# A change to a kernel

A Trainium2 kernel in Tile. Each change is traced through the code before it is run; then its result is given, and at the end why.

## The inputs

From the reference program:

~~~python
D_MODEL = 1024
BATCH = 1
SEQ = 1024
DEPTH = 1
CHUNK = 64
Q_BLOCK = 128
SB_WIDTH = D_MODEL // 2
SB_HEAD_DIM = 64
SB_HEADS = SB_WIDTH // SB_HEAD_DIM
ML_WIDTH = D_MODEL - SB_WIDTH
ML_HEADS = 4
ML_HEAD_DIM = ML_WIDTH // ML_HEADS
MIX_WIDTH = SB_WIDTH + ML_WIDTH
CONV_WIDTH = 4
IN_SIZES = (SB_WIDTH, SB_WIDTH, SB_WIDTH, 2 * ML_WIDTH, ML_WIDTH, ML_WIDTH, ML_HEADS, ML_HEADS)
IN_WIDTH = 3 * SB_WIDTH + 4 * ML_WIDTH + 2 * ML_HEADS
PEER_HEADS = 8
PEER_NKEYS = 128
PEER_EXPERTS = PEER_NKEYS * PEER_NKEYS
PEER_TOPK = 16
PEER_QDIM = 256
PEER_HALF = PEER_QDIM // 2
PEER_TOKEN_BLOCK = 128
N_MOD = 6
EPS = 1e-6
kernel_name = "hybrid_stickbreak_mlstm_peer_adaln"
_drawn_inputs = setup_inputs
def setup_inputs(seed: int = 0) -> dict:
    key = jax.random.key(seed)
    ks = jax.random.split(key, 20)
    nrm = jax.random.normal
    D = D_MODEL
    return {
        "x": nrm(ks[0], (BATCH, SEQ, D), jnp.float32),
        "c": nrm(ks[1], (BATCH, D), jnp.float32),
        "w_ada": nrm(ks[2], (DEPTH, D, N_MOD * D), jnp.float32) * (0.5 * D ** -0.5),
        "b_ada": nrm(ks[3], (DEPTH, N_MOD * D), jnp.float32) * 0.02,
        "g_norm1": 1.0 + 0.02 * nrm(ks[4], (DEPTH, D), jnp.float32),
        "w_in": nrm(ks[5], (DEPTH, D, IN_WIDTH), jnp.float32) * D ** -0.5,
        "b_igate": 0.1 * nrm(ks[6], (DEPTH, ML_HEADS), jnp.float32),
        "b_fgate": 3.0 + 3.0 * jax.random.uniform(ks[7], (DEPTH, ML_HEADS), jnp.float32),
        "conv_w": nrm(ks[8], (DEPTH, CONV_WIDTH, 2 * ML_WIDTH), jnp.float32) * CONV_WIDTH ** -0.5,
        "g_q_sb": 1.0 + 0.02 * nrm(ks[9], (DEPTH, SB_HEAD_DIM), jnp.float32),
        "g_k_sb": 1.0 + 0.02 * nrm(ks[10], (DEPTH, SB_HEAD_DIM), jnp.float32),
        "g_out_sb": 1.0 + 0.02 * nrm(ks[11], (DEPTH, SB_HEADS, SB_HEAD_DIM), jnp.float32),
        "g_out_ml": 1.0 + 0.02 * nrm(ks[12], (DEPTH, ML_HEADS, ML_HEAD_DIM), jnp.float32),
        "w_out": nrm(ks[13], (DEPTH, MIX_WIDTH, D), jnp.float32) * MIX_WIDTH ** -0.5,
        "g_norm2": 1.0 + 0.02 * nrm(ks[14], (DEPTH, D), jnp.float32),
        "w_q_peer": nrm(ks[15], (DEPTH, D, PEER_HEADS * PEER_QDIM), jnp.float32) * D ** -0.5,
        "sub_keys": nrm(ks[16], (DEPTH, PEER_HEADS, 2, PEER_NKEYS, PEER_HALF), jnp.float32) * PEER_HALF ** -0.5,
        "expert_u": nrm(ks[17], (DEPTH, PEER_EXPERTS, D), jnp.float32) * D ** -0.5,
        "expert_v": nrm(ks[18], (DEPTH, PEER_EXPERTS, D), jnp.float32),
    }
def setup_inputs(seed=0):
    import zlib
    import numpy as np
    out = dict(_drawn_inputs(seed))
    spreads = {}
    factors = {'g_norm1': 4.454,
     'b_igate': 200.0,
     'g_q_sb': 7.626,
     'g_k_sb': 7.393,
     'g_out_sb': 50.415,
     'g_out_ml': 81.545,
     'g_norm2': 15.128}
    for name, (base, spread) in spreads.items():
        noise = np.random.default_rng([zlib.crc32(name.encode()), seed]).standard_normal(out[name].shape)
        drawn = base * np.exp(spread * noise) if base else spread * noise
        out[name] = __import__('jax').numpy.asarray(drawn.astype(out[name].dtype))
    for name, factor in factors.items():
        out[name] = (out[name] * factor).astype(out[name].dtype)
    return out
~~~

## The kernel

This version passes the check below. Parts that the changes do not touch are left out, as marked.

~~~python
from contextlib import ExitStack
from itertools import islice
import concourse.bass as bass
import concourse.tile as tile
from concourse import mybir
from concourse.masks import make_identity
F32 = mybir.dt.float32
F32R = mybir.dt.float32r
BF16 = mybir.dt.bfloat16
I32 = mybir.dt.int32
U32 = mybir.dt.uint32
AF = mybir.ActivationFunctionType
ALU = mybir.AluOpType
AX = mybir.AxisListType
P = 128
S = 1024
D = 1024
# ... lines 18 to 34 stand in the diff
EPS = 1e-6
NEG = -1e30
NSEL = 128
CNT = [16, 8, 5, 4, 3, 2, 2, 2] + [1] * 8
START = [sum(CNT[:r]) for r in range(17)]
NCAND = START[16]
def woven(*parts):
    live = [[g, 0, n] for g, n in parts]
    while live:
        x = min(live, key=lambda x: x[1] / x[2])
        step = next(x[0], live)
        if step is live:
            live.remove(x)
        else:
            x[1] += step or 1
            yield step
def weave(*parts):
    run(woven(*parts))
def chain(*gs):
    for g in gs:
        yield from g
# ... lines 56 to 61 stand in the diff
class Kernel:
    def __init__(self, ctx, tc, a, outs, dbg=None):
        self.ctx, self.tc, self.nc, self.a, self.outs, self.dbg = ctx, tc, tc.nc, a, outs, dbg
    def split(self, src, hi, lo, hi_eng="s", lo_eng="v"):
        nc = self.nc
        if hi_eng == "s":
            nc.scalar.copy(hi, src)
        else:
            nc.vector.tensor_copy(hi, src)
        e = nc.vector if lo_eng == "v" else nc.gpsimd
        e.tensor_sub(lo, src, hi.bitcast(F32))
    def mm3(self, out, sh, sl, mh, ml, start, stop, skip=False):
        mm = self.nc.tensor.matmul
        mm(out, sh, mh, start=start, stop=False, skip_group_check=skip)
        mm(out, sh, ml, start=False, stop=False, skip_group_check=skip)
        mm(out, sl, mh, start=False, stop=stop, skip_group_check=skip)
    def dump(self, name, ap, sl=None):
        if self.dbg and name in self.dbg:
            dst = self.dbg[name]
            self.nc.sync.dma_start(dst if sl is None else dst[sl], ap)
# ... lines 82 to 105 left out
        self.mean64 = c.tile([P, P], F32, name="mean64")
# ... lines 107 to 131 left out
        self.mean1024 = c.tile([P, P], F32, name="mean1024")
        nc.gpsimd.memset(self.mean1024, 1.0 / D)
        self.mod = c.tile([P, 48], F32, name="mod")
        self.mod_q = c.tile([P, 2, 48], F32, name="mod_q")
        self.scol = c.tile([P, KB], F32, name="scol")
        self.scol2 = c.tile([P, KB], F32, name="scol2")
# ... lines 138 to 161 left out
        nc.scalar.activation(t, t, AF.Ln, bias=1.0)
# ... lines 163 to 168 left out
    def rsqrt_wide(self, ms, tag, n=H, pool=None):
        nc, w = self.nc, pool or self.wk
        y = w.tile([P, H], F32, tag="rw_y", name=f"rwy{tag}", bufs=2)[:, :n]
        nc.scalar.activation(y, ms, AF.Ln, bias=self.eps[:, 0:1])
        nc.scalar.activation(y, y, AF.Exp, scale=-0.5)
        t = w.tile([P, H], F32, tag="rw_t", name=f"rwt{tag}", bufs=1)[:, :n]
        nc.scalar.activation(t, y, AF.Square)
        nc.vector.scalar_tensor_tensor(out=t, in0=ms, scalar=self.eps[:, 0:1], in1=t, op0=ALU.add, op1=ALU.mult)
        nc.vector.tensor_scalar(out=t, in0=t, scalar1=-0.5, scalar2=1.5, op0=ALU.mult, op1=ALU.add)
        nc.vector.tensor_mul(y, y, t)
        return y
    def weights(self, src, name, pool=None):
        w = pool or self.wp
        wh = w.tile([P, KB, 128], F32R, tag="wh", name=f"wh{name}", bufs=2)
        wl = w.tile([P, KB, 128], F32R, tag="wl", name=f"wl{name}", bufs=2)
        for q in range(4):
            ks = slice(2 * q, 2 * q + 2)
            wf = w.tile([P, 2, 128], F32, tag="wf", name=f"wf{name}_{q}", bufs=3)
            self.nc.sync.dma_start(wf, src[:, ks])
            self.split(wf, wh[:, ks], wl[:, ks], "s", "g")
        return wh, wl
    def start(self, hp, st):
        nc, a, pp = self.nc, self.a, self.pp
        xs = st.tile([P, KB, S], F32, tag="xs", name="xs")
        self.hh = hp.tile([P, KB, S], F32R, tag="hh", name="hh")
        self.hl = hp.tile([P, KB, S], F32R, tag="hl", name="hl")
# ... lines 195 to 199 left out
                sq = st.tile([P, H], F32, tag="sq", name=f"sqx{f}_{k}", bufs=3)
# ... lines 201 to 222 left out
    def shifted(self, u, shift, hi, lo):
        nc = self.nc
        nc.scalar.activation(hi, u, AF.Identity, bias=shift)
        nc.vector.scalar_tensor_tensor(out=lo, in0=u, scalar=shift, in1=hi.bitcast(F32), op0=ALU.add,
                                       op1=ALU.subtract)
    def feat(self, nb, name, pool=None, tag="mm"):
        wh, wl = self.weights(self.a["w_in"][nb], name, pool)
        for f in range(2):
            fs = slice(f * H, f * H + H)
            ps = self.pp.tile([P, H], F32, tag=tag, name=f"ip{name}_{f}")
            for k in range(KB):
                self.mm3(ps, wh[:, k], wl[:, k], self.hh[:, k, fs], self.hl[:, k, fs], k == 0, k == KB - 1)
# ... lines 235 to 250 stand in the diff
        for isk in (1, 0):
            qk = self.parts("qk"[isk], f"s{p}")
            for f, ps in self.feat(isk * 4 + p, f"{'qk'[isk]}{p}", tag="mm" if p else "Cy"[isk]):
                nm = f"{'qk'[isk]}{p}_{f}"
                sq = w.tile([P, H], F32, tag="sq", name=f"sq{nm}", bufs=1)
                nc.scalar.activation(sq, ps, AF.Square)
                q = w.tile([P, H], F32, tag="kst", name=f"n{nm}", bufs=4)
                nc.scalar.copy(q, ps)
                ms = pp.tile([P, H], F32, tag="mm" if p else "z", name=f"ms{nm}")
# ... lines 260 to 269 left out
    def proj_v(self, nb, name, v, dst):
        nc, w = self.nc, self.wk
        for f, ps in self.feat(nb, name):
            t = w.tile([P, H], F32, tag="kst", name=f"{name}_{f}", bufs=4)
            nc.scalar.copy(t, ps)
            tp = self.pp.tile([P, H], F32, tag="mm", name=f"t{name}_{f}")
            for i in range(4):
                sl = slice(i * P, (i + 1) * P)
                nc.tensor.transpose(tp[:, sl], t[:, sl], self.ident)
# ... lines 279 to 287 stand in the diff
        kv = []
        for isk in (1, 0):
            b = 4 * isk + h
            tail = None
            hi, lo = self.parts("qk"[isk], f"m{h}")
# ... lines 293 to 302 left out
                ca = w.tile([P, H], F32, tag="kst", name=f"cacc{b}_{f}", bufs=4)
# ... lines 304 to 307 left out
                t = w.tile([P, H], F32, tag="kst", name=f"csig{b}_{f}", bufs=4)
# ... lines 309 to 316 left out
        for f, ps in self.feat(24 + h, f"o{h}"):
            o = w.tile([P, H], F32, tag="kst", name=f"o{h}_{f}", bufs=4)
            t = w.tile([P, H], F32, tag="kst", name=f"osig{h}_{f}", bufs=4)
# ... lines 320 to 324 left out
        for f, ps in self.feat(28, "g", pool):
            self.nc.scalar.activation(self.graw[:, f * H : f * H + H], ps[0:36], AF.Identity, bias=self.bif[0:36, 0:1])
    def gates(self):
        nc, w, pp, c = self.nc, self.wk, self.pp, self.cp
        sel = w.tile([4, 4, P], F32, tag="sq", name="sel", bufs=1)
# ... lines 330 to 368 left out
        self.bias = {}
        for T in range(1, NT):
            B = c.tile([P, T, 4], F32, name=f"B{T}")
            pt = tot[:, T - 1]
            if T > 1:
                nc.vector.tensor_tensor(out=B[:, 0 : T - 1], in0=self.bias[T - 1],
                                        in1=pt.unsqueeze(1).to_broadcast([P, T - 1, 4]), op=ALU.add)
            nc.vector.tensor_add(B[:, T - 1], self.ucol[:, T - 1], pt)
            self.bias[T] = B
# ... lines 378 to 384 stand in the diff
        n = width - off
        diag, first, last = j * P >= t0, j == nb - 1, j == 0
        z = [pp.tile([P, H], F32, tag="z", name=f"z{nm}_{e}")[:, :n] for e in range(2)]
        ts = slice(q0 + off, q0 + width)
# ... lines 389 to 402 left out
        nc.scalar.activation(L, L, AF.Ln, bias=1.0)
# ... lines 404 to 407 left out
        mm(Cl, self.tri_r, Lh, start=first, stop=False, skip_group_check=True)
        mm(Cl, self.tri_r, Ll, start=False, stop=True, skip_group_check=True)
        W = new("W", 2)
        nc.vector.tensor_sub(W, zs, Cl)
        if not last:
            mm(Cl, self.cot_r, Lh, start=False, stop=False, skip_group_check=True)
            mm(Cl, self.cot_r, Ll, start=False, stop=True, skip_group_check=True)
# ... lines 415 to 478 stand in the diff
        nc.sync.dma_start(raw, src)
        hi, lo = [w.tile([P, n], F32R, tag=f"q{x}{tag}", name=f"q{x}r{nm}", bufs=2) for x in "hl"]
        self.split(raw, hi, lo, "s", "g")
        return hi, lo
    def stream(self, src, nm, tag):
        nc, w = self.nc, self.ak
        got = {}
        def get(j):
            if j not in got:
                raw = w.tile([P, 2, P], F32, tag="kvr", name=f"kvr{nm}_{j}", bufs=3)
                nc.sync.dma_start(raw, src[:, j])
                got[j] = [w.tile([P, 2, P], F32R, tag=f"k{x}{tag}", name=f"kv{x}{nm}_{j}", bufs=2) for x in "hl"]
                self.split(raw, *got[j], "s", "g")
            hi, lo = got[j]
            return [(hi[:, x], lo[:, x]) for x in range(2)]
# ... lines 494 to 514 stand in the diff
        for j in range(nb):
            off = max(0, j * P - t0)
            live = slice(off, n)
            (kjh, kjl), (vjh, vjl) = kv(j)
# ... lines 519 to 547 left out
        nc.vector.tensor_mul(y, N, d)
        sq = w.tile([P, H], F32, tag="sq", name=f"sqm{nmh}", bufs=1)[:, :n]
        nc.scalar.activation(sq, y, AF.Square)
        ms = pp.tile([P, H], F32, tag="z", name=f"ms{nmh}")[:, :n]
# ... lines 552 to 681 stand in the diff
        ixf = new("ixf", 2, 16)
        v.tensor_copy(ixf, tix)
        i1, i2 = ixf[:, :, 0], ixf[:, :, 1]
        cand = new("cand", NCAND)
# ... lines 686 to 695 left out
        bp = new("bp", 16, dt=U32)
# ... lines 697 to 703 left out
        pos = new("pos", 16, dt=BF16)
# ... lines 705 to 715 left out
        st = new("st", 16, dt=I32)
        v.tensor_single_scalar(st, xi, 63, op=ALU.bitwise_and)
        stf = X
        v.tensor_copy(stf, st)
        e1 = new("e1", 16)
        v.tensor_sub(e1, xs, stf)
# ... lines 722 to 734 stand in the diff
        v.tensor_reduce(out=sm, in_=g, axis=AX.X, op=ALU.add)
        v.reciprocal(sm, sm)
        v.tensor_tensor(out=g, in0=g, in1=sm.to_broadcast([P, nt, 16]), op=ALU.mult)
    def lookup(self, pos, row, op, val, out, nm, w):
# ... lines 739 to 741 left out
        v.tensor_tensor(out=hit, in0=pos.unsqueeze(2).to_broadcast(bc),
                        in1=self.rows[:, row].unsqueeze(1).to_broadcast(bc), op=op)
        big = w.tile(bc, F32, tag="big", name=f"big{nm}_{row}", bufs=1)
        nc.gpsimd.tensor_tensor(out=big, in0=hit, in1=val.unsqueeze(3).to_broadcast(bc), op=ALU.mult)
# ... lines 746 to 786 stand in the diff
        nc.vector.tensor_copy(i1, tp[:, 0:P])
        i2g = wb.tile([P, 2, P], F32, tag="wi2", name=f"wi2_{T}")
# ... lines 789 to 795 stand in the diff
                nm = f"{T}_{hf}_{q}"
                o1 = wb.tile([P, P, 4], BF16, tag="wo1", name=f"wo1_{nm}", bufs=4)
                nc.vector.tensor_tensor(out=o1, in0=self.iota_b, in1=i1[:, ts].unsqueeze(1).to_broadcast([P, P, 4]),
                                        op=ALU.is_equal)
                o2 = wb.tile([P, 4, P], F32, tag="wo2", name=f"wo2_{nm}", bufs=4)
                if q % 8 in ACT_HOT:
                    for t in range(4):
                        nc.scalar.activation(o2[:, t], self.iota, AF.Abs, bias=i2n[:, ts.start + t : ts.start + t + 1])
                    nc.scalar.activation(o2, o2, AF.Relu, scale=-1.0, bias=1.0)
                else:
                    nc.vector.tensor_tensor(out=o2, in0=self.iota.unsqueeze(1).to_broadcast([P, 4, P]),
                                            in1=i2g[:, 0, ts].unsqueeze(2).to_broadcast([P, 4, P]), op=ALU.is_equal)
# ... lines 808 to 819 stand in the diff
        y = dn.tile([P, KB, ND], F32, tag="dy", name="dy", bufs=1)
        held = []
        for b in range(NB):
# ... lines 823 to 829 left out
            vh = dn.tile([P, D], F32R, tag="vh", name=f"vh{b}", bufs=GB + 1)
            vl = dn.tile([P, D], F32R, tag="vl", name=f"vl{b}", bufs=GB + 1)
# ... lines 832 to 842 left out
            g3 = g.rearrange("p (g t) -> p g t", t=TB)
            nc.vector.tensor_mul(g3, g3, wt[:, :, b % BB])
            gh = dn.tile([P, ND], F32R, tag="dgh", name=f"dgh{b}", bufs=GB + 1)
# ... lines 846 to 859 stand in the diff
    def dense_out(self, y, held, first):
        nc = self.nc
        for i in range(KB):
            ds = slice(i * P, (i + 1) * P)
# ... lines 864 to 871 stand in the diff
                    nc.vector.tensor_add(y[:, i, cs], y[:, i, cs], ps)
    def build(self):
        tc, nc, ctx, a = self.tc, self.nc, self.ctx, self.a
        self.consts()
# ... lines 876 to 886 stand in the diff
        self.pp = pool("ps", 2, space=bass.MemoryType.PSUM)
        self.kv = {}
        with ExitStack() as st:
            open_ = lambda n: st.enter_context(tc.tile_pool(name=n, bufs=1, reuse_waits="tile"))
# ... lines 891 to 898 left out
            with tc.tile_pool(name="st", bufs=1, reuse_waits="tile") as self.wk:
                self.start(hp, self.wk)
                self.gates_in(self.wk)
            self.wk = self.ak = open_("wk")
            run(self.proj_sb(0))
# ... lines 904 to 942 stand in the diff
    x = g["x"][0]
    def col(v):
        return np.ascontiguousarray(v.reshape(-1, P).T)
# ... lines 946 to 984 left out
    outs = [nc.dram_tensor(f"out_{i}_dram", shape, F32, kind="ExternalOutput").ap() for i, (shape, _) in enumerate(OUTS)]
# ... lines 986 to 989 left out
~~~

## The check

Each version is built for the chip and then run in the instruction-level simulator with its race detector on. The run must end, and the outputs must be finite and agree with the reference within bounds. A version can fail by a data race, a semaphore race, a deadlock, NaN or inf, wrong values, a read of memory that it has not written, or a refusal by the build. The simulator fills memory that was never written with NaN and refuses most reads of bytes that still belong to an earlier tile. Tile gives a tile its slot at its first write; tiles of one tag take their slots in the order in which the code first writes them, while other ready work may be reordered; a deadlock over slots is found when the kernel is built.

## Change 1, to the kernel above

~~~diff
--- before.py
+++ after.py
@@ -18,17 +18,18 @@
 KB = D // P
 H = 512
 NT = S // P
-ND = 640
-TG = ND // P
-NG = NT - TG
-GRP = [(0, 320), (320, 320)]
-SETS = [(0, 5), (5, 3)]
-CUTS = [[(0, 384), (384, 256)], [(0, 384)]]
-UNITS = [(0, 3), (3, 2), (5, 2), (7, 1)]
-CW = 384
+ND = 576
+G = S - ND
+NH = G // P
+HALF = G % P
+ND0 = ND - H
+GRP = [(0, ND // 2), (ND // 2, ND // 2)]
+UNITS = [(0, 4), (4, 2), (6, 2)]
 TB = 32
 BB = 4
 Y_STEP = 2.5
+Y_BY = 500
+G_STEP = 4.0
 ACT_HOT = (1, 3, 5, 7)
 NB = 128
 GB = 2
@@ -56,6 +57,14 @@
 def weighed(g, weight):
     for _ in g:
         yield weight
+def urgent(tc, g, by):
+    end = object()
+    while True:
+        with tc.high_priority(by):
+            step = next(g, end)
+        if step is end:
+            return
+        yield step
 def run(g):
     for _ in g:
         pass
@@ -235,16 +244,15 @@
             yield f, ps
     def parts(self, tag, name):
         w = self.wk
-        return [w.tile([P, ND], F32R, tag=tag + x, name=f"{tag}{x}{name}", bufs=2) for x in "hl"]
+        return [w.tile([P, H], F32R, tag=tag + x, name=f"{tag}{x}{name}", bufs=2) for x in "hl"]
     def keep(self, src, f, parts, kv, q):
         nc = self.nc
-        n = min(H, ND - f * H)
-        es = slice(f * H, f * H + n)
         if kv is not None:
             nc.sync.dma_start(kv[:, 4 * f : 4 * f + 4, 0], src.rearrange("p (i n) -> p i n", n=P))
         elif f:
-            nc.sync.dma_start(q, src[:, n:])
-        self.split(src[:, :n], parts[0][:, es], parts[1][:, es], "s", "g")
+            nc.sync.dma_start(q, src)
+        if not f:
+            self.split(src, parts[0], parts[1], "s", "g")
     def proj_sb(self, p):
         nc, w, pp = self.nc, self.wk, self.pp
         kv = []
@@ -279,9 +287,8 @@
             t = w.tile([P, H], F32, tag="kst", name=f"d{name}_{f}", bufs=4)
             nc.scalar.copy(t, tp)
             nc.sync.dma_start(dst[:, 4 * f : 4 * f + 4, 1], t.rearrange("p (i n) -> p i n", n=P))
-            n = min(H, ND - f * H)
-            es = slice(f * H, f * H + n)
-            self.split(t[:, :n], v[0][:, es], v[1][:, es], "s", "g")
+            if not f:
+                self.split(t, v[0], v[1], "s", "g")
             yield
     def proj_ml(self, h):
         nc, w = self.nc, self.wk
@@ -378,7 +385,7 @@
     def stick_step(self, c, j, k, q, v):
         nc, w, pp = self.nc, self.ak, self.pp
         mm = nc.tensor.matmul
-        t0, width, q0, C, Y, name, own = c
+        t0, width, q0, C, Y, name = c
         nb = (t0 + width) // P
         nm = f"{name}_{j}"
         off = max(0, j * P - t0)
@@ -415,64 +422,41 @@
         nc.scalar.activation(W, W, AF.Exp)
         Wh, Wl = new("Wh", 2, F32R), new("Wl", 2, F32R)
         self.split(W, Wh, Wl, "v", "g")
-        self.mm3(Y[:, :, off:], v[0], v[1], Wh, Wl, first and own, last, True)
+        self.mm3(Y[:, :, off:], v[0], v[1], Wh, Wl, first, last, True)
     def stick(self, p, u):
         nc, w, pp = self.nc, self.ak, self.pp
-        s0, n0 = SETS[u][0] * P, SETS[u][1] * P
-        y = w.tile([P, n0], F32, tag="yo", name=f"ysb{p}_{u}", bufs=1)
-        def open_(t0, n):
-            if u and n == P:
-                CY = pp.tile([P, 2, 2, P], F32, tag="C", name=f"CY{p}_{t0}")
-                return t0, n, t0 - s0, CY[:, 0], CY[:, 1], f"{p}_{t0}", False
-            C, Y = [pp.tile([P, 2, 256], F32, tag=t, name=f"{t}{p}_{t0}")[:, :, :n] for t in "Cy"]
-            return t0, n, t0 - s0, C, Y, f"{p}_{t0}", True
-        def close(c):
-            t0, n, _, _, Y, _, _ = c
+        s0 = u * H
+        y = w.tile([P, H], F32, tag="yo", name=f"ysb{p}_{u}", bufs=1)
+        if u:
+            q = self.load_q(self.qs_d[p], f"s{p}", "", H)
+            kv = self.stream(self.kvs_d[p], f"s{p}", "")
+        else:
+            kh, kl, qh, ql, vh, vl = self.kv["s", p]
+            q = qh, ql
+            kv = lambda j: [(kh[:, j * P : (j + 1) * P], kl[:, j * P : (j + 1) * P]), (vh[:, j], vl[:, j])]
+        runs = []
+        for t0 in (s0 + 256, s0):
+            C, Y = [pp.tile([P, 2, 256], F32, tag=t, name=f"{t}{p}_{t0}") for t in "Cy"]
+            runs.append((t0, 256, t0 - s0, C, Y, f"{p}_{t0}"))
+        for j in range(4 * u + 3, -1, -1):
+            k, v = kv(j)
+            for c in runs:
+                if j * P < c[0] + c[1]:
+                    self.stick_step(c, j, k, q, v)
+                    yield
+        for t0, n, c0, _, Y, _ in runs:
             for e in range(2):
                 es = slice(64 * e, 64 * e + 64)
-                nc.scalar.copy(y[es, t0 - s0 : t0 - s0 + n], Y[es, e])
-        if u:
-            q = self.load_q(self.qs_d[p], f"s{p}", "", S - ND)
-            kv = self.stream(self.kvs_d[p], f"s{p}", "")
-            cs = [open_(896, 128), open_(640, 256)]
-            for j in range(7, -1, -1):
-                k, v = kv(j)
-                for c in cs:
-                    if j * P < c[0] + c[1]:
-                        self.stick_step(c, j, k, q, v)
-                        yield
-            for c in cs:
-                close(c)
-        else:
-            kh, kl, qh, ql, vh, vl = self.kv["s", p]
-            def run_(cs):
-                for t0, n in cs:
-                    c = open_(t0, n)
-                    for j in range((t0 + n) // P - 1, -1, -1):
-                        js = slice(j * P, (j + 1) * P)
-                        self.stick_step(c, j, (kh[:, js], kl[:, js]), (qh, ql), (vh[:, j], vl[:, j]))
-                        yield
-                    close(c)
-            live = [run_([(512, 128)]), run_([(256, 256), (0, 256)])]
-            while live:
-                for g in list(live):
-                    if next(g, live) is live:
-                        live.remove(g)
-                    else:
-                        yield
-        for c0, n in CUTS[u]:
-            cs = slice(c0, c0 + n)
-            yf = y[:, cs]
-            sq = w.tile([P, H], F32, tag="sq", name=f"sqy{p}_{u}_{c0}", bufs=1)[:, :n]
-            nc.scalar.activation(sq, yf, AF.Square)
-            ms = pp.tile([P, H], F32, tag="z", name=f"msy{p}_{u}_{c0}")[:, :n]
-            nc.tensor.matmul(ms, self.mean64, sq, start=True, stop=True)
-            r = self.rsqrt_wide(ms, f"y{p}_{u}_{c0}", n, w)
-            nc.vector.scalar_tensor_tensor(out=yf, in0=yf, scalar=self.gsb[:, p : p + 1], in1=r, op0=ALU.mult,
-                                           op1=ALU.mult)
-            self.dump("ysb", yf, (slice(p * P, (p + 1) * P), slice(s0 + c0, s0 + c0 + n)))
-            nc.sync.dma_start(self.mix_d[u][p][:, cs], yf)
-            yield
+                nc.scalar.copy(y[es, c0 : c0 + n], Y[es, e])
+        sq = w.tile([P, H], F32, tag="sq", name=f"sqy{p}_{u}", bufs=1)
+        nc.scalar.activation(sq, y, AF.Square)
+        ms = pp.tile([P, H], F32, tag="z", name=f"msy{p}_{u}")
+        nc.tensor.matmul(ms, self.mean64, sq, start=True, stop=True)
+        r = self.rsqrt_wide(ms, f"y{p}_{u}", H, w)
+        nc.vector.scalar_tensor_tensor(out=y, in0=y, scalar=self.gsb[:, p : p + 1], in1=r, op0=ALU.mult, op1=ALU.mult)
+        self.dump("ysb", y, (slice(p * P, (p + 1) * P), slice(s0, s0 + H)))
+        nc.sync.dma_start(self.mix_d[u][p], y)
+        yield
     def load_q(self, src, nm, tag, n):
         nc, w = self.nc, self.ak
         raw = w.tile([P, n], F32, tag="qraw", name=f"qraw{nm}", bufs=2)
@@ -494,21 +478,21 @@
         return get
     def mlstm(self, h, u):
         nc, w, pp = self.nc, self.ak, self.pp
-        f = u >= 2
+        f = u > 0
         t0, n = UNITS[u][0] * P, UNITS[u][1] * P
         q0 = 0 if f else t0
         fs = slice(t0, t0 + n)
         nb = (t0 + n) // P
         nmh = f"m{h}_{u}"
         if f:
-            qh, ql = self.load_q(self.qm_d[h][:, t0 - ND : t0 - ND + n], nmh, "m", n)
+            qh, ql = self.load_q(self.qm_d[h][:, t0 - H : t0 - H + n], nmh, "m", n)
             kv = self.stream(self.kvm_d[h], nmh, "m")
-            both = pp.tile([P, 2, 256], F32, tag="y", name=f"nd{nmh}")
+            both = pp.tile([P, 2, 256], F32, tag="mm", name=f"nd{nmh}")
             N, dn = both[:, 0, :n], both[:, 1, :n]
         else:
             kh, kl, qh, ql, vh, vl = self.kv["m", h]
             kv = lambda j: [(x[:, j * P : (j + 1) * P] for x in (kh, kl)), (x[:, j] for x in (vh, vl))]
-            N, dn = [pp.tile([P, H], F32, tag="yC"[u], name=f"{x}{nmh}")[:, :n] for x in ("num", "den")]
+            N, dn = [pp.tile([P, H], F32, tag="y", name=f"{x}{nmh}")[:, :n] for x in ("num", "den")]
         new = lambda t, nm, b=2, dt=F32: w.tile([P, 256 if f else H], dt, tag="m" * f + t, name=nm, bufs=2 if f else b)
         dmb = new("dmb", f"dmb{nmh}")[:, :n]
         nc.sync.dma_start(dmb, self.dm_d[h, fs].partition_broadcast(P))
@@ -552,130 +536,126 @@
         nc.tensor.matmul(ms, self.mean128, sq, start=True, stop=True)
         r = self.rsqrt_wide(ms, nmh, n, w)
         nc.vector.scalar_tensor_tensor(out=y, in0=y, scalar=self.gml[:, h : h + 1], in1=r, op0=ALU.mult, op1=ALU.mult)
-        nc.sync.dma_start(self.mix_d[f][4 + h][:, t0 - f * ND : t0 - f * ND + n], y)
+        nc.sync.dma_start(self.mix_d[f][4 + h][:, t0 - f * H : t0 - f * H + n], y)
         yield
     def out_proj(self, f, w):
         nc, a, pp = self.nc, self.a, self.pp
-        t0, n = SETS[f][0] * P, SETS[f][1] * P
-        cuts = [(slice(c, c + m), slice(t0 + c, t0 + c + m), m) for c, m in CUTS[f]]
+        gl = slice(f * H, f * H + H)
         if f:
-            big = lambda nm: [w.tile([P, KB, n], F32, tag="big1", name=nm, bufs=1)]
+            mx = [self.dh.tile([P, KB, H], F32R, tag=f"big{x}", name=f"mx{x}", bufs=1) for x in "hl"]
         else:
-            big = lambda nm: [self.dh.tile([P, KB, n], F32R, tag=f"big{x}", name=f"{nm}{x}", bufs=1) for x in "hl"]
-        mx = big(f"mx{f}")
-        cost = n / ND
+            mx = [w.tile([P, KB, H], F32, tag="whole", name="mx", bufs=1)]
         for k in range(KB):
-            for lo, gl, m in cuts:
-                v = mx[0][:, k, lo] if f else w.tile([P, CW], F32, tag="kst", name=f"mx{k}_{m}", bufs=4)[:, :m]
-                nc.sync.dma_start(v, self.mix_d[f][k][:, lo])
-                if k >= 4:
-                    o = w.tile([P, CW], F32, tag="rq", name=f"mo{f}_{k}_{m}", bufs=2)[:, :m]
-                    nc.sync.dma_start(o, self.o_d[k - 4][:, gl])
-                    nc.vector.tensor_mul(v, v, o)
-                if not f:
-                    self.split(v, mx[0][:, k, lo], mx[1][:, k, lo], "s", "v")
-        yield 8 * cost
-        acc = w.tile([P, ND], F32, tag="acc", name=f"acc{f}", bufs=1)
+            v = w.tile([P, H], F32, tag="kst", name=f"mx{f}_{k}", bufs=4) if f else mx[0][:, k]
+            nc.sync.dma_start(v, self.mix_d[f][k])
+            if k >= 4:
+                o = w.tile([P, H], F32, tag="rq", name=f"mo{f}_{k}", bufs=2)
+                nc.sync.dma_start(o, self.o_d[k - 4][:, gl])
+                nc.vector.tensor_mul(v, v, o)
+            if f:
+                self.split(v, mx[0][:, k], mx[1][:, k], "s", "v")
+        yield 7
+        acc = w.tile([P, H], F32, tag="acc", name=f"acc{f}", bufs=1)
         for i in range(KB):
-            wt = self.whole(w, a["w_out"][i], f"wo{i}") if f else self.weights(a["w_out"][i], f"wo{i}", w)
-            for c, (lo, gl, m) in enumerate(cuts):
-                ps = pp.tile([P, H], F32, tag="mm", name=f"op{f}_{i}_{c}")[:, :m]
-                self.product(ps, wt, mx, lo)
-                x1 = w.tile([P, CW], F32, tag="kst", name=f"xr{f}_{i}_{c}", bufs=4)[:, :m]
-                nc.sync.dma_start(x1, a["xT"][:, i, gl])
-                nc.vector.scalar_tensor_tensor(out=x1, in0=ps, scalar=self.mod[:, 16 + i : 17 + i], in1=x1,
-                                               op0=ALU.mult, op1=ALU.add)
-                nc.sync.dma_start(self.x1_d[i][:, gl], x1)
-                self.dump("x1T", x1, (slice(i * P, (i + 1) * P), gl))
-                if i:
-                    sq = w.tile([P, CW], F32, tag="sq", name=f"sqh{f}_{i}_{c}", bufs=2)[:, :m]
-                    nc.scalar.activation(sq, x1, AF.Square)
-                    nc.gpsimd.tensor_add(acc[:, lo], acc[:, lo], sq)
-                else:
-                    nc.scalar.activation(acc[:, lo], x1, AF.Square)
-                if f:
-                    self.to_tokens(i, x1, self.x1t_d, w)
-            yield 6 * cost
-        r = []
-        for c, (lo, gl, m) in enumerate(cuts):
-            ms = pp.tile([P, H], F32, tag="mm", name=f"msh{f}_{c}")[:, :m]
-            nc.tensor.matmul(ms, self.mean1024, acc[:, lo], start=True, stop=True)
-            r.append(self.rsqrt_wide(ms, f"h{f}_{c}", m, w))
-        h2 = big(f"h2{f}")
-        if not f:
+            wt = self.weights(a["w_out"][i], f"wo{i}", w) if f else self.whole(w, a["w_out"][i], f"wo{i}")
+            ps = pp.tile([P, H], F32, tag="mm", name=f"op{f}_{i}")
+            self.product(ps, wt, mx)
+            x1 = w.tile([P, H], F32, tag="kst", name=f"xr{f}_{i}", bufs=4)
+            nc.sync.dma_start(x1, a["xT"][:, i, gl])
+            nc.vector.scalar_tensor_tensor(out=x1, in0=ps, scalar=self.mod[:, 16 + i : 17 + i], in1=x1, op0=ALU.mult,
+                                           op1=ALU.add)
+            nc.sync.dma_start(self.x1_d[i][:, gl], x1)
+            self.dump("x1T", x1, (slice(i * P, (i + 1) * P), gl))
+            if i:
+                sq = w.tile([P, H], F32, tag="sq", name=f"sqh{f}_{i}", bufs=1)
+                nc.scalar.activation(sq, x1, AF.Square)
+                nc.gpsimd.tensor_add(acc, acc, sq)
+            else:
+                nc.scalar.activation(acc, x1, AF.Square)
+            if not f:
+                self.to_tokens(i, x1, self.x1t_d, w)
+            yield 6
+        ms = pp.tile([P, H], F32, tag="mm", name=f"msh{f}")
+        nc.tensor.matmul(ms, self.mean1024, acc, start=True, stop=True)
+        r = self.rsqrt_wide(ms, f"h{f}", H, w)
+        if f:
+            h2 = [self.dh.tile([P, KB, ND], F32R, tag=f"big{x}", name=f"dh{x}", bufs=1) for x in "hl"]
             self.dhh, self.dhl = h2
+            h2 = [x[:, :, ND0:] for x in h2]
+        else:
+            h2 = [w.tile([P, KB, H], F32, tag="whole", name="h2", bufs=1)]
         for k in range(KB):
-            for c, (lo, gl, m) in enumerate(cuts):
-                u = w.tile([P, CW], F32, tag="kst", name=f"h2{f}_{k}_{c}", bufs=4)[:, :m]
-                nc.sync.dma_start(u, self.x1_d[k][:, gl])
-                nc.vector.scalar_tensor_tensor(out=u, in0=u, scalar=self.scol2[:, k : k + 1], in1=r[c], op0=ALU.mult,
-                                               op1=ALU.mult)
-                sh = self.mod[:, 24 + k : 25 + k]
-                if f:
-                    nc.scalar.activation(h2[0][:, k, lo], u, AF.Identity, bias=sh)
-                    self.to_tokens(k, h2[0][:, k, lo], self.h2_d, w)
-                else:
-                    self.shifted(u, sh, h2[0][:, k, lo], h2[1][:, k, lo])
-            yield 5 * cost
+            u = w.tile([P, H], F32, tag="kst", name=f"h2{f}_{k}", bufs=4)
+            nc.sync.dma_start(u, self.x1_d[k][:, gl])
+            nc.vector.scalar_tensor_tensor(out=u, in0=u, scalar=self.scol2[:, k : k + 1], in1=r, op0=ALU.mult,
+                                           op1=ALU.mult)
+            sh = self.mod[:, 24 + k : 25 + k]
+            if f:
+                self.shifted(u, sh, h2[0][:, k], h2[1][:, k])
+                if ND0:
+                    e = w.tile([P, ND0], F32, tag="h2e", name=f"h2e{k}", bufs=2)
+                    nc.sync.dma_start(e, self.h2e_d[k])
+                    self.split(e, self.dhh[:, k, 0:ND0], self.dhl[:, k, 0:ND0], "s", "g")
+            else:
+                nc.scalar.activation(h2[0][:, k], u, AF.Identity, bias=sh)
+                self.to_tokens(k, h2[0][:, k], self.h2_d, w)
+                if ND0:
+                    nc.sync.dma_start(self.h2e_d[k], h2[0][:, k, G:])
+            yield 5
         self.h2[f] = h2
-    def product(self, ps, wt, x, cols):
+    def product(self, ps, wt, x):
         for k in range(KB):
             if len(x) == 2:
-                self.mm3(ps, wt[0][:, k], wt[1][:, k], x[0][:, k, cols], x[1][:, k, cols], k == 0, k == KB - 1)
+                self.mm3(ps, wt[0][:, k], wt[1][:, k], x[0][:, k], x[1][:, k], k == 0, k == KB - 1)
             else:
-                self.nc.tensor.matmul(ps, wt[:, k], x[0][:, k, cols], start=k == 0, stop=k == KB - 1)
+                self.nc.tensor.matmul(ps, wt[:, k], x[0][:, k], start=k == 0, stop=k == KB - 1)
     def whole(self, w, src, name):
         w = w.tile([P, KB, 128], F32, tag="wfull", name=f"wt{name}", bufs=3)
         self.nc.sync.dma_start(w, src)
         return w
     def to_tokens(self, i, src, dst, w):
         nc = self.nc
-        nm = f"{dst[0].name}_{i}"
-        tp = self.pp.tile([P, H], F32, tag="y", name=f"tp{nm}")
-        tk = w.tile([P, CW], F32, tag="rq", name=f"tk{nm}", bufs=2)
-        for q in range(NG):
+        nm = f"{dst.name}_{i}"
+        tp = self.pp.tile([P, H], F32, tag="mm", name=f"tp{nm}")
+        for q in range(4):
             nc.tensor.transpose(tp[:, q * P : (q + 1) * P], src[:, q * P : (q + 1) * P], self.ident)
-        nc.scalar.copy(tk, tp[:, 0 : NG * P])
-        for q in range(NG):
-            nc.sync.dma_start(dst[q][:, i * P : (i + 1) * P], tk[:, q * P : (q + 1) * P])
+        tk = w.tile([P, H], F32, tag="rq", name=f"tk{nm}", bufs=2)
+        nc.scalar.copy(tk, tp)
+        nc.sync.dma_start(dst[:, :, i * P : (i + 1) * P], tk.rearrange("p (q n) -> p q n", n=P))
     def route(self, f, w):
         nc, a, pp = self.nc, self.a, self.pp
-        nt = SETS[f][1]
-        cost = nt / TG
         for hp in range(16):
             if hp % 2 == 0:
-                top = w.tile([P, nt, 2, 16], F32, tag="top", name=f"top{f}_{hp}", bufs=2)
-                tix = w.tile([P, nt, 2, 16], U32, tag="tix", name=f"tix{f}_{hp}", bufs=2)
-            wt = self.whole(w, a["w_q"][hp], f"wq{hp}") if f else self.weights(a["w_q"][hp], f"wq{hp}", w)
-            sk = w.tile([P, P], F32, tag="sk", name=f"sk{f}_{hp}", bufs=2)
+                top = w.tile([P, 4, 2, 16], F32, tag="top", name=f"top{f}_{hp}", bufs=2)
+                tix = w.tile([P, 4, 2, 16], U32, tag="tix", name=f"tix{f}_{hp}", bufs=2)
+            nm = f"{f}_{hp}"
+            wt = self.weights(a["w_q"][hp], f"wq{hp}", w) if f else self.whole(w, a["w_q"][hp], f"wq{hp}")
+            sk = w.tile([P, P], F32, tag="sk", name=f"sk{nm}", bufs=2)
             nc.sync.dma_start(sk, a["skT"][:, hp])
-            for c, (c0, m) in enumerate(CUTS[f]):
-                nm = f"{f}_{hp}_{c}"
-                lo = slice(c0, c0 + m)
-                ps = pp.tile([P, H], F32, tag="mm", name=f"pq{nm}")[:, :m]
-                self.product(ps, wt, self.h2[f], lo)
-                q = w.tile([P, CW], F32, tag="rq", name=f"rq{nm}", bufs=2)[:, :m]
-                nc.scalar.copy(q, ps)
-                sc = pp.tile([P, H], F32, tag="mm", name=f"sc{nm}")
-                for i in range(m // P):
-                    ts = slice(i * P, (i + 1) * P)
-                    nc.tensor.matmul(sc[:, ts], q[:, ts], sk, start=True, stop=True)
-                for i in range(m // P):
-                    s = sc[:, i * P : (i + 1) * P]
-                    t, ix = top[:, c0 // P + i, hp % 2], tix[:, c0 // P + i, hp % 2]
-                    nc.vector.max(out=t[:, 0:8], in_=s)
-                    nc.vector.max_index(ix[:, 0:8], t[:, 0:8], s)
-                    mr = w.tile([P, P], F32, tag="mr", name=f"mr{nm}_{i}", bufs=2)
-                    nc.vector.match_replace(out=mr, in_to_replace=t[:, 0:8], in_values=s, imm_value=NEG)
-                    nc.vector.max(out=t[:, 8:16], in_=mr)
-                    nc.vector.max_index(ix[:, 8:16], t[:, 8:16], mr)
-            yield 11 * cost
+            ps = pp.tile([P, H], F32, tag="mm", name=f"pq{nm}")
+            self.product(ps, wt, self.h2[f])
+            q = w.tile([P, H], F32, tag="rq", name=f"rq{nm}", bufs=2)
+            nc.scalar.copy(q, ps)
+            sc = pp.tile([P, H], F32, tag="mm", name=f"sc{nm}")
+            for i in range(4):
+                ts = slice(i * P, (i + 1) * P)
+                nc.tensor.matmul(sc[:, ts], q[:, ts], sk, start=True, stop=True)
+            for i in range(4):
+                s = sc[:, i * P : (i + 1) * P]
+                t, ix = top[:, i, hp % 2], tix[:, i, hp % 2]
+                nc.vector.max(out=t[:, 0:8], in_=s)
+                nc.vector.max_index(ix[:, 0:8], t[:, 0:8], s)
+                mr = w.tile([P, P], F32, tag="mr", name=f"mr{nm}_{i}", bufs=2)
+                nc.vector.match_replace(out=mr, in_to_replace=t[:, 0:8], in_values=s, imm_value=NEG)
+                nc.vector.max(out=t[:, 8:16], in_=mr)
+                nc.vector.max_index(ix[:, 8:16], t[:, 8:16], mr)
+            yield 9
             if hp % 2:
                 self.level2(f, hp // 2, top, tix, w)
-                yield 14 * cost
+                yield 11
     def level2(self, f, h, top, tix, w):
         nc, v = self.nc, self.nc.vector
-        nt = SETS[f][1]
+        nt = 4
         nm = f"{f}_{h}"
         new = lambda t, *shape, dt=F32: w.tile([P, nt, *shape], dt, tag=t, name=f"{t}{nm}", bufs=1)
         s1, s2 = top[:, :, 0], top[:, :, 1]
@@ -722,13 +702,13 @@
         v.tensor_sub(pos, pos, stf)
         e2 = dX
         self.lookup(pos, 1, ALU.is_equal, i2, e2, nm, w)
-        if f:
+        if not f:
             v.scalar_tensor_tensor(out=xs, in0=e1, scalar=2.0, in1=e2, op0=ALU.mult, op1=ALU.add)
             v.tensor_copy(self.idx[:, :, h], xs)
-        else:
-            v.tensor_copy(self.i2[:, :, h], e2)
-            v.tensor_scalar(out=self.i1[:, :, h], in0=e1, scalar1=1.0 / 64, scalar2=None, op0=ALU.mult)
-        g = self.gate[:, SETS[f][0] : SETS[f][0] + nt, h]
+        src, dst = (slice(0, 4), slice(1, 5)) if f else (slice(3, 4), slice(0, 1))
+        v.tensor_copy(self.i2[:, dst, h], e2[:, src])
+        v.tensor_scalar(out=self.i1[:, dst, h], in0=e1[:, src], scalar1=1.0 / 64, scalar2=None, op0=ALU.mult)
+        g = self.gate[:, 4 * f : 4 * f + 4, h]
         v.tensor_tensor(out=g, in0=bs, in1=bs[:, :, 0:1].to_broadcast([P, nt, 16]), op=ALU.subtract)
         nc.scalar.activation(g, g, AF.Exp)
         sm = new("sm", 1)
@@ -746,41 +726,61 @@
         v.tensor_reduce(out=out, in_=big.rearrange("p t q k -> p t k q"), axis=AX.X, op=ALU.add)
     def gather(self, T):
         nc, a, g = self.nc, self.a, self.gp
+        half = T == NH
+        n = HALF if half else P
+        ns = NSEL * n // P
         h2 = g.tile([P, D], F32, tag="gh2", name=f"gh2_{T}", bufs=1)
-        nc.sync.dma_start(h2, self.h2_d[T - TG])
-        idx = self.idx[:, T - TG].rearrange("p h k -> p (h k)")
-        A = g.tile([P, NSEL], F32, tag="gA", name=f"gA{T}", bufs=2)
-        for k in range(NSEL):
+        nc.sync.dma_start(h2[0:n], self.h2_d[0:n, T])
+        idx = self.idx[:, T].rearrange("p h k -> p (h k)")
+        gate = self.gate[:, T].rearrange("p h k -> p (h k)")
+        if half:
+            nc.sync.dma_start(h2[n:P], self.h2_d[0:n, T])
+            ix = g.tile([P, NSEL], I32, tag="gix", name="gix", bufs=1)
+            gt = g.tile([P, NSEL], F32, tag="ggt", name="ggt", bufs=1)
+            for dst, src in ((ix, idx), (gt, gate)):
+                nc.vector.tensor_copy(dst[0:n, 0:ns], src[0:n, 0:ns])
+                nc.sync.dma_start(dst[n:P, 0:ns], src[0:n, ns:NSEL])
+            idx, gate = ix[:, 0:ns], gt[:, 0:ns]
+        A = g.tile([P, NSEL], F32, tag="gA", name=f"gA{T}", bufs=2)[:, 0:ns]
+        for k in range(ns):
             u = g.tile([P, D], F32, tag="gu", name=f"gu{T}_{k}", bufs=4)
             nc.gpsimd.indirect_dma_start(out=u, out_offset=None, in_=a["U"],
                                          in_offset=bass.IndirectOffsetOnAxis(ap=idx[:, k : k + 1], axis=0))
             nc.vector.scalar_tensor_tensor(out=u, in0=u, scalar=1.0, in1=h2, op0=ALU.mult, op1=ALU.mult,
                                            accum_out=A[:, k : k + 1])
-            yield
-        nc.scalar.activation(A, A, AF.Gelu)
-        nc.vector.tensor_mul(A, A, self.gate[:, T].rearrange("p h k -> p (h k)"))
+            yield G_STEP
+        self.gelu(A, A)
+        nc.vector.tensor_mul(A, A, gate)
         y = g.tile([P, D], F32, tag="gy", name=f"gy{T}", bufs=1)
         nc.vector.memset(y, 0.0)
-        for k in range(NSEL):
+        for k in range(ns):
             vv = g.tile([P, D], F32, tag="gu", name=f"gv{T}_{k}", bufs=4)
             nc.gpsimd.indirect_dma_start(out=vv, out_offset=None, in_=a["V"],
                                          in_offset=bass.IndirectOffsetOnAxis(ap=idx[:, k : k + 1], axis=0))
             nc.vector.scalar_tensor_tensor(out=y, in0=vv, scalar=A[:, k : k + 1], in1=y, op0=ALU.mult, op1=ALU.add)
-            yield
+            yield G_STEP
         x1 = g.tile([P, D], F32, tag="gu", name=f"gx1_{T}", bufs=4)
-        nc.sync.dma_start(x1, self.x1t_d[T - TG])
+        if half:
+            nc.sync.dma_start(x1[0:n], y[n:P])
+            nc.vector.tensor_add(y[0:n], y[0:n], x1[0:n])
+            x1 = g.tile([P, D], F32, tag="gu", name=f"gx2_{T}", bufs=4)
+        nc.sync.dma_start(x1[0:n], self.x1t_d[0:n, T])
         g2 = g.tile([P, D], F32, tag="gu", name=f"g2_{T}", bufs=4)
-        nc.sync.dma_start(g2, self.g2_d.partition_broadcast(P))
-        nc.vector.tensor_mul(y, y, g2)
-        nc.vector.tensor_add(y, y, x1)
-        nc.sync.dma_start(self.outs[0][(T - TG) * P : (T - TG + 1) * P, :], y)
+        nc.sync.dma_start(g2[0:n], self.g2_d.partition_broadcast(n))
+        nc.vector.tensor_mul(y[0:n], y[0:n], g2[0:n])
+        nc.vector.tensor_add(y[0:n], y[0:n], x1[0:n])
+        nc.sync.dma_start(self.outs[0][T * P : T * P + n, :], y[0:n])
+    def gelu(self, out, x):
+        self.nc.scalar.activation(out, x, AF.Gelu)
     def gathers(self):
-        for T in range(TG, NT):
+        for T in range((G + P - 1) // P):
             yield from self.gather(T)
     def wbuild(self, T, wb):
         nc, pp = self.nc, self.pp
-        srcs = [x[:, T].rearrange("p h k -> p (h k)") for x in (self.i1, self.i2, self.gate)]
-        tp = pp.tile([P, H], F32, tag="z", name=f"wtp{T}")
+        tag = "z" if T else "mm"
+        gate = self.gate[:, 3 + T]
+        srcs = [x.rearrange("p h k -> p (h k)") for x in (self.i1[:, T], self.i2[:, T], gate)]
+        tp = pp.tile([P, H], F32, tag=tag, name=f"wtp{T}")
         for i, src in enumerate(srcs):
             nc.tensor.transpose(tp[:, i * P : (i + 1) * P], src, self.ident)
         i1 = wb.tile([P, P], BF16, tag="wi1", name=f"wi1_{T}")
@@ -789,7 +789,7 @@
         nc.vector.tensor_copy(i2g, tp[:, P : 3 * P].rearrange("p (a b) -> p a b", b=P))
         i2n = wb.tile([P, P], F32, tag="wi3", name=f"wi3_{T}")
         nc.vector.tensor_scalar(out=i2n, in0=i2g[:, 0], scalar1=-1.0, scalar2=None, op0=ALU.mult)
-        for hf in range(P // TB):
+        for hf in range(0 if T else (P - ND0) // TB, P // TB):
             st = wb.tile([P, P, TB], F32, tag="wst", name=f"wst{T}_{hf}", bufs=2)
             for q in range(TB // 4):
                 ts = slice(TB * hf + 4 * q, TB * hf + 4 * q + 4)
@@ -808,12 +808,12 @@
                 m = wb.tile([P, P, 4], F32, tag="wm", name=f"wm_{nm}", bufs=4)
                 nc.gpsimd.tensor_tensor(out=m, in0=o1, in1=i2g[:, 1, ts].unsqueeze(1).to_broadcast([P, P, 4]),
                                         op=ALU.mult)
-                ps = pp.tile([P, 4, P], F32, tag="z", name=f"wps{nm}")
+                ps = pp.tile([P, 4, P], F32, tag=tag, name=f"wps{nm}")
                 for t in range(4):
                     nc.tensor.matmul(ps[:, t], o2[:, t], m[:, :, t], start=True, stop=True)
                 nc.scalar.copy(st[:, :, 4 * q : 4 * q + 4], ps.rearrange("p t n -> p n t"))
                 yield 1.8
-            nc.sync.dma_start(self.w_d[P // TB * T + hf], st)
+            nc.sync.dma_start(self.w_d[P // TB * T + hf - (P - ND0) // TB], st)
     def dense(self, dn):
         nc, a, pp = self.nc, self.a, self.pp
         hh, hl = self.dhh, self.dhl
@@ -846,14 +846,14 @@
             gl = dn.tile([P, ND], F32R, tag="dgl", name=f"dgl{b}", bufs=GB + 1)
             self.split(g, gh, gl)
             held.append((vh, vl, gh, gl))
-            yield
-            if len(held) > GB or b == NB - 1:
-                self.dense_out(y, held, b <= GB)
+            yield 6
+            while len(held) > GB or (held and b == NB - 1):
+                self.dense_out(y, held[:GB], b <= GB)
                 held = held[GB:]
-                yield
+                yield 12
         for i in range(KB):
             x1 = dn.tile([P, ND], F32, tag="dg", name=f"dx1_{i}", bufs=3)
-            nc.sync.dma_start(x1, self.x1_d[i][:, 0:ND])
+            nc.sync.dma_start(x1, self.x1_d[i][:, G:])
             nc.vector.scalar_tensor_tensor(out=x1, in0=y[:, i], scalar=self.mod[:, 40 + i : 41 + i], in1=x1,
                                            op0=ALU.mult, op1=ALU.add)
             nc.sync.dma_start(self.outs[1][i * P : (i + 1) * P, :], x1)
@@ -864,8 +864,8 @@
             for ci, (c0, n) in enumerate(GRP):
                 cs = slice(c0, c0 + n)
                 ps = self.pp.tile([P, H], F32, tag="mm" if ci else "y", name=f"dy{i}_{ci}")[:, :n]
-                for q, (vh, vl, gh, gl) in enumerate(held[:GB]):
-                    self.mm3(ps, vh[:, ds], vl[:, ds], gh[:, cs], gl[:, cs], q == 0, q == GB - 1)
+                for q, (vh, vl, gh, gl) in enumerate(held):
+                    self.mm3(ps, vh[:, ds], vl[:, ds], gh[:, cs], gl[:, cs], q == 0, q == len(held) - 1)
                 if first:
                     nc.vector.tensor_copy(y[:, i, cs], ps)
                 else:
@@ -876,11 +876,12 @@
         pool = lambda n, b, **kw: ctx.enter_context(tc.tile_pool(name=n, bufs=b, **kw))
         dr = pool("dr", 1, space=bass.MemoryType.DRAM)
         tiles = lambda nm, n, shape: [dr.tile(shape, F32, name=f"{nm}{i}") for i in range(n)]
-        self.o_d, self.mix_d = tiles("o_d", 4, [P, S]), [tiles(f"mix_d{f}_", KB, [P, n * P]) for f, (_, n) in enumerate(SETS)]
+        self.o_d, self.mix_d = tiles("o_d", 4, [P, S]), [tiles(f"mix_d{f}_", KB, [P, H]) for f in range(2)]
         self.kvs_d, self.kvm_d = tiles("kvs_d", 4, [P, NT, 2, P]), tiles("kvm_d", 4, [P, NT, 2, P])
-        self.qs_d, self.qm_d = tiles("qs_d", 4, [P, S - ND]), tiles("qm_d", 4, [P, S - ND])
+        self.qs_d, self.qm_d = tiles("qs_d", 4, [P, H]), tiles("qm_d", 4, [P, H])
         self.x1_d = tiles("x1_d", KB, [P, S])
-        self.x1t_d, self.h2_d = tiles("x1t_d", NG, [P, D]), tiles("h2_d", NG, [P, D])
+        self.x1t_d, self.h2_d = dr.tile([P, 4, D], F32, name="x1t_d"), dr.tile([P, 4, D], F32, name="h2_d")
+        self.h2e_d = tiles("h2e_d", KB, [P, ND0])
         self.dm_d, self.enm_d = dr.tile([4, S], F32, name="dm_d"), dr.tile([4, S], F32, name="enm_d")
         self.g2_d = dr.tile([D], F32, name="g2_d")
         self.w_d = dr.tile([ND // TB, P, NB, TB], F32, name="w_d")
@@ -904,39 +905,44 @@
             self.gates()
             rest = self.mod_rest(self.wk)
             for h in range(4):
-                weave((self.proj_ml(h), 6), (self.stick(h, 0), 13))
-                units = [(self.mlstm(h, 1), 6), (self.mlstm(h, 0), 4)]
+                weave((self.proj_ml(h), 6), (self.stick(h, 0), 7))
                 if h < 3:
-                    weave((self.proj_sb(h + 1), 6), *units, (islice(rest, 11), 11))
+                    weave((self.proj_sb(h + 1), 6), (self.mlstm(h, 0), 5), (islice(rest, 11), 11))
                 else:
-                    weave((chain(*map(self.proj_o, range(4))), 8), *units, (rest, 1))
-        self.dh, sel = pool("dh", 1, reuse_waits="tile"), pool("selp", 1, reuse_waits="tile")
-        self.i1 = sel.tile([P, TG, 8, 16], F32, tag="i1", name="i1")
-        self.i2 = sel.tile([P, TG, 8, 16], F32, tag="i2", name="i2")
-        self.idx = sel.tile([P, NG, 8, 16], I32, tag="idx", name="idx")
+                    weave((chain(*map(self.proj_o, range(4))), 8), (self.mlstm(h, 0), 5), (rest, 1))
+        run_in = lambda name, side="left": tc.tile_pool(name=name, bufs=1, side=side, reuse_waits="tile")
+        sel = ctx.enter_context(run_in("selp"))
+        self.i1 = sel.tile([P, 5, 8, 16], F32, tag="i1", name="i1")
+        self.i2 = sel.tile([P, 5, 8, 16], F32, tag="i2", name="i2")
+        self.idx = sel.tile([P, 4, 8, 16], I32, tag="idx", name="idx")
         self.gate = sel.tile([P, NT, 8, 16], F32, tag="gate", name="gate")
-        run_in = lambda name, side: tc.tile_pool(name=name, bufs=1, side=side, reuse_waits="tile")
-        def left():
-            with run_in("wk0", "left") as w:
+        self.h2 = {}
+        def first():
+            with run_in("wk0") as w:
                 yield from chain(self.out_proj(0, w), self.route(0, w))
-            with run_in("wb", "left") as w:
-                yield from chain(*(self.wbuild(T, w) for T in range(TG)))
-        def right():
+            if ND0:
+                with run_in("wb0") as w:
+                    yield from self.wbuild(0, w)
+        def second():
             with run_in("ak3", "right") as self.ak:
-                y = lambda p: (self.stick(p, 1), 16)
-                m = lambda h: (chain(self.mlstm(h, 2), self.mlstm(h, 3)), 17)
-                yield from weighed(chain(woven(y(0)), *(woven(y(p), m(p - 1)) for p in (1, 2, 3)), woven(m(3))), Y_STEP)
+                y = lambda p: (self.stick(p, 1), 15)
+                m = lambda h: (chain(self.mlstm(h, 1), self.mlstm(h, 2)), 16)
+                yield from urgent(tc, weighed(chain(woven(y(0)), *(woven(y(p), m(p - 1)) for p in (1, 2, 3)), woven(m(3))), Y_STEP), Y_BY)
+        weave((first(), 1), (second(), 1))
+        self.dh = ctx.enter_context(run_in("dh"))
+        self.gp = ctx.enter_context(run_in("gp"))
+        def third():
             with run_in("wk1", "right") as w:
                 yield from chain(self.out_proj(1, w), self.route(1, w))
-        self.h2 = {}
-        weave((left(), 1), (right(), 1))
-        self.gp = pool("gp", 1, reuse_waits="tile")
-        with tc.tile_pool(name="dn", bufs=1, reuse_waits="tile") as dn:
-            weave((self.dense(dn), 2 * NB), (self.gathers(), NG * 256))
+            with run_in("wb", "right") as w:
+                yield from chain(*(self.wbuild(T, w) for T in range(1, 5)))
+            with run_in("dn", "right") as dn:
+                yield from self.dense(dn)
+        weave((third(), 1), (self.gathers(), 1))
 OUTS = [((S - ND, D), "float32"), ((D, ND), "float32")]
 def assemble(got):
     import numpy as np
-    return np.concatenate([got[1].T, got[0]]).reshape(1, S, D)
+    return np.concatenate([got[0], got[1].T]).reshape(1, S, D)
 def layouts(inputs):
     import numpy as np
     g = {k: np.asarray(v) for k, v in inputs.items()}
~~~

### Trace

1. Hunks in order.
 - Constants: ND=576, G=448, NH=3, HALF=64, ND0=64, GRP=(0,288),(288,288), UNITS=(0,4),(4,2),(6,2). SETS, CUTS, TG, NG and CW go.
 - `urgent`: a priority wrapper around a generator.
 - `parts`, `keep`, `proj_v`: 512-wide parts, split only when f=0.
 - `stick_step`, `stick`: two 256-wide runs, PSUM tags C and y.
 - `mlstm`: `both` moves to tag mm; unit 0 is 512 wide.
 - `out_proj`, `product`, `to_tokens`, `route`: halves of 512. f=0 is plain fp32, f=1 is split; new DRAM `h2e_d`.
 - `level2`: slices of idx, i1, i2 and gate.
 - `gather`: a half tile. `wbuild`: a partial tile 0, with tag mm. `dense`: flush loop and columns `G:`.
 - `build`, `assemble`: DRAM shapes, pool order, weaves, output order.

2. Parts. `w.tile([P, H], F32R, ...)` and `if not f: self.split(src, parts[0], parts[1], ...)` fill all 512 columns from f=0. For f=1, `nc.sync.dma_start(q, src)` sends 512 columns to a [P, H] `qs_d`/`qm_d`, and k and v go through `kv[:, 4*f : 4*f+4]`, blocks 4 to 7. Does any u=0 reader need block 4? In stick u=0 j runs 3..0, and mlstm unit 0 has nb=4, so j runs 0..3. `kh[:, j*P:(j+1)*P]` ends at 512. Closed.

3. Stick runs. For u=1, s0=512: runs (768,256,q0=256) and (512,256,q0=0). At j=7, run 768 has off=max(0,896-768)=128; `mm3(Y[:, :, off:], ..., first, last, True)` has start=True and writes columns 128:256 of both heads. At j=6, off=0 and start=False: columns 0:128 have clear bits and overwrite, 128:256 add. The Trainium skill's PSUM page gives exactly that for a first_mm that clears the whole bank. Could two start groups meet in one bank? Each run now has its own C and Y tile of 2 KiB, so the shared `CY` bank and its `own` flag have both disappeared. Run 512 starts at j=5 (640<768) with off=128, nb=6, so `first` holds. The last trip j=0 sets `last`. `q` is `load_q(..., H)`, whose slices reach 512. Closed.

4. PSUM slots: four tags, two banks each. Stick u=1 holds both C and both y slots, and z rotates within it. Does anything woven with it want C or y? `to_tokens` has moved to "mm", `wbuild(0)` uses `tag = "z" if T else "mm"`, i.e. mm, and `both` is mm. Previously the stick of u=1 also held both C slots while mlstm ran beside it, so only y changes for mlstm. In `first`, pq is read by `nc.scalar.copy(q, ps)` before sc is written, so one mm slot suffices while `both` holds the other. Can `both` wait for ever? Its printed epilogue uses z, and sticks never use mm, so its holder finishes without another mm slot. No cycle in the printed lines; the middle of mlstm is left out.

5. `urgent`. `with tc.high_priority(by): step = next(g, end)` raises the priority of `second`. Could early instructions overtake same-tag writers? First writes per tag follow code order. The ak3 tags belong to that pool alone, and mm order is preserved, so only independent work moves. The yielded step is Y_STEP, as `weighed` supplies. Whether the pool entered inside the priority context matters is builder behaviour and cannot be settled here.

6. mlstm. f units: t0=512, n=256 reads `qm_d[h][:, 0:256]`; t0=768 reads 256:512. `both[:, 0, :n]` fits with n=256. Outputs go to `mix_d[1][4+h][:, 0:256]` and 256:512; unit 0 fills `mix_d[0]` 0:512. `new` for unit 0 is [P, H], n=512. Do all 512 columns have writers before out_proj? Sticks copy `y[es, c0:c0+n]` for c0=256 and 0, then store all of y. `weave((first...),(second...))` ends before `third` is traced. Closed.

7. out_proj(0): `mx` and `h2` share tag "whole", bufs=1. h2's first write waits on mx's last product, which comes earlier and needs nothing from h2. `to_tokens` makes four transposes of 128 columns and one [P,4,128] DMA into `dst[:, :, i*P:(i+1)*P]`, matching `[P, 4, D]`. `h2[0][:, k, G:]` is 448:512, 64 wide, into h2e_d [P,64]. out_proj(1): dhh is [P,8,576], columns 64: from `shifted`, columns 0:64 from h2e_d. Tag big holds mx of 512 then dhh of 576; mx's readers all precede h2. The route slice `x[:, :, ND0:]` is 512 wide, one bank. Closed.

8. level2. f=0: idx gets 4 tiles; src 3:4 goes to dst 0:1. f=1: src 0:4 goes to dst 1:5 of a 5-tile i1. gate gets `4*f:4*f+4`, all eight tiles. `wbuild(T)` reads `gate[:, 3+T]`, tile 3 for T=0 and tile 7 for T=4. Its hf runs 2,3 for T=0: tokens 448..511, to w_d 0,1. T=1 gives 4+0-2=2; T=4, hf=3 gives 16+3-2=17, the last of 576/32=18. dhh columns carry the same order. Closed.

9. Gather, T=3: n=64, ns=64. `ix[0:64, 0:64]` by copy, `ix[64:128, 0:64]` by DMA from columns 64:128; likewise gt. h2 gets both partition halves, and `memset(y)` covers 128 rows. Are integer indices harmed by a VectorE copy? They lie below 16384, and the vector page states exactness below 2^24. The upper half's sum comes by `dma_start(x1[0:n], y[n:P])`, then an add at partitions 0:64 on both inputs, same quadrant. Rows written: 384..447, the end of [448, D]. gu takes gx1, gx2 and g2 from 4 slots. Closed.

10. Dense flush. b=2: held 3, outputs 2 with first=True, keeps 1. b=4: the same with first=False. b=126 leaves 1; b=127 has 2, flushes, and the list is empty, ending the `while`. Three buffers per tag match the peak of 3. `x1_d[i][:, G:]` is 576 wide. `assemble` puts got[0] (tokens 0..447) first. g2_d comes from `rest`, run to its end by h=3.

11. Space. Dense: dh 2×18432 against 2×20480, dy 18432 against 20480, and the ND-wide tiles shrink; gp grows 1024 B and sel 512 B. The first phase loses dh entirely and gains a 16 KiB `whole`. Stacks nest: sel, dh, gp on the left after wk0/wb0 close; wk1, wb, dn in turn on the right. No phase looks tighter than before.

12. Removed names (TG, NG, SETS, CUTS, CW): every printed use is changed; hidden lines cannot be checked. The riskiest new access is the folded half tile, whose `y[n:P]` move is closed by the add into `y[0:n]` before the store. Next is `both` in mm, closed by sticks never using mm. No fault was found, so the forecast is a pass, with residual doubt over slot scheduling.

Verdict before the run: it passes the check (chance of passing: 80 in 100).

### Result

The version passed the check.

## Why change 1 passed

A near version deadlocked:

~~~text
DeadlockException: Deadlock detected!
Tile big0_0_0_6858 (needed by I-6859, InstTensorTensor from kernel.py::725) is waiting for a slot of tag 'big' of pool 'wk0' (bufs=1); all of that tag's slots are held by h2_5900.
Tile dmbm3_1_9657 (needed by I-9658, InstDMACopy from kernel.py::498) is waiting for a slot of tag 'mdmb' of pool 'ak3' (bufs=2); all of that tag's slots are held by dmbm2_1_8311, dmbm2_2_8882.
Tile ixf0_1_7335 (needed by I-7336, InstTensorCopy from kernel.py::663) is waiting for a slot of tag 'ixf' of pool 'wk0' (bufs=1); all of that tag's slots are held by ixf0_0_6812.
[cut]
~~~

From that version to this one:

~~~diff
--- before.py
+++ after.py
@@ -545,5 +545,5 @@
             mx = [self.dh.tile([P, KB, H], F32R, tag=f"big{x}", name=f"mx{x}", bufs=1) for x in "hl"]
         else:
-            mx = [w.tile([P, KB, H], F32, tag="big", name="mx", bufs=1)]
+            mx = [w.tile([P, KB, H], F32, tag="whole", name="mx", bufs=1)]
         for k in range(KB):
             v = w.tile([P, H], F32, tag="kst", name=f"mx{f}_{k}", bufs=4) if f else mx[0][:, k]
@@ -584,5 +584,5 @@
             h2 = [x[:, :, ND0:] for x in h2]
         else:
-            h2 = [w.tile([P, KB, H], F32, tag="big", name="h2", bufs=1)]
+            h2 = [w.tile([P, KB, H], F32, tag="whole", name="h2", bufs=1)]
         for k in range(KB):
             u = w.tile([P, H], F32, tag="kst", name=f"h2{f}_{k}", bufs=4)
@@ -943,5 +943,5 @@
 def assemble(got):
     import numpy as np
-    return np.concatenate([got[1].T, got[0]]).reshape(1, S, D)
+    return np.concatenate([got[0], got[1].T]).reshape(1, S, D)
 def layouts(inputs):
     import numpy as np
~~~

The easiest place to break is the new fp32 `h2` of the first half. It stays live through all of `route(0, w)`, since `self.product(ps, wt, self.h2[f])` reads it for every `hp` from 0 to 15. Meanwhile `level2` runs after each odd `hp`, and `lookup` allocates `tag="big"` with `bufs=1` from the same pool `wk0`.

The two lines that keep it right give `mx` and `h2` the tag `"whole"`, so `lookup` has a slot of its own. `mx` then shares only with `h2`, and its last product precedes `h2`'s first write.

In the near version those two tiles carried `tag="big"`. The message shows `big0_0_0` waiting for a slot held by `h2`. `h2` is released only after the products of `hp` up to 15. The first `level2` has copied its `tix` into `ixf0_0` and stops at its first `lookup`, so the second cannot write `ixf0_1` and its `tix` is never read out. `tix` has two slots, so the route at `hp` 6 finds none free and cannot go on to 15. The cycle rests on the message plus the rule that tiles of one tag share its `bufs` slots.

`ixf0_1` waiting on `ixf0_0` follows from the same stall. The `mdmb` wait in `ak3` is likely a consequence, through shared PSUM slots. The kernel before the change used `bigh`, `bigl` and `big1`, which cannot meet `big`.

On a chip. No chip run of this version is shown, and a pass in the simulator leaves that open.

The trace in hindsight. Step 7 came nearest: it closed `mx` against `h2` in tag "whole", but never compared that tag with `lookup`'s `big`, the collision the near version shows. The outcome was reached without the main risk being tested.

False in step 7: "Tag big holds mx of 512 then dhh of 576". The tags there are `bigh` and `bigl`, from `tag=f"big{x}"`.

Step 11's "No phase looks tighter than before" was not added up: `gp` now coexists with `wk1` and `wb`, where it earlier shared only the `dn` phase. The build settles that it fits.

Step 5 is false where it speaks of "the pool entered inside the priority context": `second` enters `ak3` before `urgent` first opens `tc.high_priority(by)`, so that doubt does not arise.

The result also settles for the simulator the open points of step 4 (the left-out middle of `mlstm`) and step 12 (names in hidden lines).

To carry over. When a long-lived tile moves into a pool that other code also allocates from, compare its tag with every tag used in that pool while it is live, here `lookup`'s single-slot `big` during `route`.
